# A change to a kernel

A Trainium2 kernel in raw Bass. Each change is traced through the code before it is run; then its result is given, and at the end why.

## The inputs

From the reference program:

~~~python
D_MODEL = 1024
BATCH = 1
SEQ = 256
DEPTH = 2
GLA_HEADS = 4
GLA_VW = D_MODEL // 2
GLA_DV = GLA_VW // GLA_HEADS
GLA_KW = GLA_VW // 2
GLA_DK = GLA_KW // GLA_HEADS
GLA_LORA = 16
GLA_TAU = 16.0
GLA_CHUNK = 64
RWKV_W = D_MODEL - GLA_VW
RWKV_HEAD = 64
RWKV_HEADS = RWKV_W // RWKV_HEAD
RWKV_W_LORA = 32
RWKV_A_LORA = 32
RWKV_G_LORA = 96
RWKV_LNX_EPS = 64e-5
ATT_HEADS = 8
ATT_HEAD = D_MODEL // ATT_HEADS
IDX_HEADS = 8
IDX_DIM = 64
TOPK_MAX = 256
Q_BLOCK = 128
ROPE_THETA = 10000.0
NEG = -1e30
PEER_HEADS = 8
PEER_DKEY = 128
PEER_NKEYS = 128
PEER_N_EXPERTS = PEER_NKEYS * PEER_NKEYS
PEER_TOPK = 16
PEER_TOKEN_BLOCK = 128
DN_ALPHA = (2 * DEPTH) ** 0.25
DN_BETA = (8 * DEPTH) ** -0.25
LN_EPS = 1e-5
N_EVEN = (DEPTH + 1) // 2
N_ODD = DEPTH // 2
GLA_SPLITS = (GLA_KW, GLA_KW, GLA_VW, GLA_VW, GLA_LORA)
RWKV_SPLITS = (RWKV_W, RWKV_W, RWKV_W, RWKV_W_LORA, RWKV_A_LORA, RWKV_G_LORA)
GLA_IN = sum(GLA_SPLITS)
RWKV_IN = sum(RWKV_SPLITS)
F32 = jnp.float32
def setup_inputs(seed=0):
    out = dict(first_inputs(seed))
    for name, value in second_inputs(seed + 1).items():
        if name != "x":
            out[name + "_2"] = value
    return out
def setup_inputs(seed=0):
    import zlib
    import numpy as np
    out = dict(_drawn_inputs(seed))
    spreads = {}
    factors = {'gla_a_b': 3.246,
     'rwkv_w2': 8.0,
     'rwkv_lnx_b': 2.705,
     'norm_mix_g_2': 3.392,
     'conv_b_2': 11.827,
     'conv_ln_g_2': 18.013,
     'conv_ln_b_2': 16.28,
     'hgrn_onorm_g_2': 8.0,
     'norm_xa_g_2': 8.0,
     'norm_mem_g_2': 7.655,
     'router_group_b_2': 64.0,
     'router_expert_b_2': 43.904,
     'final_norm_g_2': 7.858,
     'norm_ffn_g_2': 8.0,
     'router_group_w_2': 3.857,
     'router_expert_w_2': 3.713,
     'moe_w_gate_2': 3.492,
     'moe_w_up_2': 3.306,
     'moe_w_down_2': 3.3}
    for name, (base, spread) in spreads.items():
        noise = np.random.default_rng([zlib.crc32(name.encode()), seed]).standard_normal(out[name].shape)
        drawn = base * np.exp(spread * noise) if base else spread * noise
        out[name] = jnp.asarray(drawn.astype(out[name].dtype))
    for name, factor in factors.items():
        out[name] = (out[name] * factor).astype(out[name].dtype)
    return out
~~~

## The kernel

This version passes the check below. Parts that the changes do not touch are left out, as marked.

~~~python
from contextlib import ExitStack
import numpy as np
import concourse.bass as bass
from concourse import mybir
ALU = mybir.AluOpType
ACT = mybir.ActivationFunctionType
AXX = mybir.AxisListType.X
F32 = mybir.dt.float32
U32 = mybir.dt.uint32
I32 = mybir.dt.int32
F32R = mybir.dt.float32r
P = 128
T = 256
# ... lines 14 to 26 left out
NKEYS = 128
# ... lines 28 to 32 left out
JC = 2
TG = 32
JG = 8
PEER_SLOTS = NKEYS // JC
# ... lines 37 to 111 left out
def two_blocks(nc, x, mem, consts, cols, rows, small, subk, wfix, peer, moe, gtab, ctab, kvtab, out):
    ring_at = -(-nc.sbuf_base // 32) * 32
    ring = nc.alloc_sbuf_tensor("ring", [P, NSLOT, SLOT], F32)
# ... lines 115 to 131 left out
    htab = nc.dram_tensor("hidden_table", (P, NKEYS * T), F32).ap()
# ... lines 133 to 176 left out
    def S(name):
        if name not in sems:
            sems[name] = nc.alloc_semaphore(name)
        return sems[name]
# ... lines 181 to 887 left out
    g_out = [A(4096 * n, NKEYS, TG) for n in range(2)]
    ohI = [A(10240 + 1024 * n, 8, P) for n in range(2)]
    ohJ = [A(12288 + 1024 * n, 8, P) for n in range(2)]
    h_out = [ring[:, 1, 2048 * n:2048 * n + 2048].rearrange("p (j t) -> p j t", j=JG) for n in range(2)]
    g_in = [A(2048 * n, T // TG, JG, TG) for n in range(2)]
    h_in = [A(4096 + 2048 * n, JG, T) for n in range(2)]
# ... lines 894 to 951 left out
    GROUPS = T // 8
    SHARE = TG // 8
    BLOCK = JG // JC
# ... lines 955 to 957 left out
    def groups_at(l, c):
        first, many = GATES_FROM[l], GATES_TO - GATES_FROM[l]
        return [g for g in range(GROUPS) if first + g * many // GROUPS == c]
    half_full = [S(f"half{h}_loaded") for h in range(2 * NSLOT)]
    g_stored = [S(f"g_stored{q}") for q in range(2)]
    h_stored = [S(f"h_stored{q}") for q in range(2)]
# ... lines 964 to 980 left out
    def peer_tensor(pe, l):
# ... lines 982 to 1005 left out
        hb, gb = PEER_SLOTS * l, GROUPS * l
        def experts_h(c):
            if c >= 2:
                pe.wait_ge(S("h_gelu"), hb + c - 1)
            for j in range(JC):
                m = JC * (hb + c) + j
                pe.wait_ge(S("w1_lo"), m + 1)
                for k in range(KD):
                    last = three_passes(pe, ps[:, c % 2, j * T:(j + 1) * T],
                                        (u_hi[m % NB][:, k, :], u_lo[m % NB][:, k, :]),
                                        (xT_hi[:, k, :], xT_lo[:, k, :]), k == 0, k == KD - 1)
                last.then_inc(S("h_mm"), 1)
        def turn_slots():
            pe.wait_ge(S("slots_ready"), 2 * l + 1)
            for n, src in enumerate((slotI, slotJ, slotG)):
                for tt in range(TT):
                    o = (2 * (n % 2) + tt) * P
                    last = pe.transpose(ps[:, 6 + n // 2, o:o + P], src[:, tt, :], ident)
            last.then_inc(S("slots_mm"), 1)
        def gates(g):
            pe.wait_ge(S("g_onehot"), gb + g + 1)
            pe.wait_ge(S("g_gated"), gb + g + 1)
            if g >= 2:
                pe.wait_ge(S("g_ev"), gb + g - 1)
            u = g % 2
            for t in range(8):
                last = pe.matmul(ps[:, 2 + 2 * u + t // 4, t % 4 * P:(t % 4 + 1) * P], ohI[u][:, t, :],
                                 ohJ[u][:, t, :], start=True, stop=True)
            last.then_inc(S("g_mm"), 1)
        def experts_y(c):
            pe.wait_ge(S("coef"), hb + c + 1)
            for j in range(JC):
                m = JC * (hb + c) + j
                pe.wait_ge(S("w2_lo"), m + 1)
                for tt in range(TT):
                    q = slice(tt * P, (tt + 1) * P)
                    for h in range(2):
                        d = slice(512 * h, 512 * h + 512)
                        last = three_passes(pe, bank(4 + 2 * tt + h), (coef_hi[c % 2][:, j, q], coef_lo[c % 2][:, j, q]),
                                            (v_hi[m % NB][:, d], v_lo[m % NB][:, d]),
                                            c == 0 and j == 0, c == PEER_SLOTS - 1 and j == JC - 1)
                last.then_inc(S("y_mm"), 1)
        pe.wait_ge(S("psc_ev"), 8 * l + 8)
        pe.wait_ge(S("x_split"), l + 1)
        for c in range(PEER_SLOTS):
            experts_h(c)
            if c == SLOTS_AT[l]:
                turn_slots()
            for g in groups_at(l, c):
                gates(g)
        pe.wait_ge(S("g_ev"), gb + GROUPS)
        for c in range(PEER_SLOTS):
            experts_y(c)
    def peer_scalar(act, l):
        hb, gb = PEER_SLOTS * l, GROUPS * l
        def round_x():
            act.wait_ge(S("rows_taken"), ROWS_T[f"xtp{l}"] + 4)
            act.copy(xT_hi, xT[:, :, :]).then_inc(S("x_hi"), 1)
        if l == 0:
            round_x()
        for g in range(4):
            act.wait_ge(S("pq_mm"), 4 * l + g + 1)
            act.copy(qTp[:, 2 * g:2 * g + 2, :], bank(4 + g, 2, T)).then_inc(S("pq_ev"), 1)
        if l == 1:
            std_on_scalar(act, "nm", rsm_m)
        for b in range(8):
            tt, c, h4 = b // 4, b // 2 % 2, b % 2
            act.wait_ge(S("psc_mm"), 8 * l + b + 1)
            act.copy(s_sb[:, tt, 8 * c + 4 * h4:8 * c + 4 * h4 + 4, :], bank(b, 4, P)).then_inc(S("psc_ev"), 1)
        if l == 1:
            memory_scalar(act)
            round_x()
        def split_u(c, j):
            m = JC * (hb + c) + j
            if j == 0:
                act.wait_ge(*u_loaded(l, c))
            if c >= 2:
                act.wait_ge(S("h_mm"), m - NB + 1)
            act.copy(u_hi[m % NB], u_raw(c, j)).then_inc(S("w1_hi"), 1)
        def gelu(c):
            q = c // BLOCK
            act.wait_ge(S("h_mm"), JC * (hb + c + 1))
            if c % BLOCK == 0 and q >= 2:
# ... lines 1089 to 1098 stand in the diff
            if g % SHARE == 0 and c >= 2:
                act.wait_ge(g_stored[c % 2], 16 * (4 * l + c // 2))
# ... lines 1101 to 1109 stand in the diff
                act.wait_ge(*v_loaded(l, c))
            if c == 1:
                act.wait_ge(S("h_mm"), JC * (hb + PEER_SLOTS))
            if c >= 2:
                act.wait_ge(S("y_mm"), m - NB + 1)
            act.copy(v_hi[m % NB], v_raw(c, j)).then_inc(S("w2_hi"), 1)
        def round_coef(c):
            act.wait_ge(S("coef_full"), hb + c + 1)
            if c == 1:
                act.wait_ge(S("h_mm"), JC * (hb + PEER_SLOTS))
            if c >= 2:
                act.wait_ge(S("y_mm"), JC * (hb + c - 1))
            at = c % BLOCK * JC
            act.copy(coef_hi[c % 2], h_in[c // BLOCK % 2][:, at:at + JC, :]).then_inc(S("coef_hi"), 1)
        for c in range(2):
            for j in range(JC):
                split_u(c, j)
        for c in range(PEER_SLOTS):
            if c + 2 < PEER_SLOTS:
                split_u(c + 2, 0)
            if c == PEER_SLOTS - 1:
                split_v(0, 0)
                round_coef(0)
                split_v(0, 1)
            gelu(c)
            if c + 2 < PEER_SLOTS:
                split_u(c + 2, 1)
            if c == EXP_AT[l]:
                act.wait_ge(S("gate_in"), l + 1)
                act.activation(bv, bv, ACT.Exp).then_inc(S("gate_exp"), 1)
            for g in groups_at(l, c):
                take_gates(g)
        for c in range(1, PEER_SLOTS):
            split_v(c, 0)
            round_coef(c)
            split_v(c, 1)
        std_on_scalar(act, f"lnf{l}", lnst2[:, :, 14:15])
    def peer_vector(dve, l):
        hb, gb = PEER_SLOTS * l, GROUPS * l
        take_transposed(dve, xT, f"xtp{l}")
        done, spent, paced = 0, 0, False
        def split_x():
            dve.wait_ge(S("x_hi"), l + 1)
            if l == 1:
                dve.wait_ge(S("kv_stored"), 32)
            dve.tensor_tensor(xT_lo, xT[:, :, :], xT_hi.bitcast(F32), ALU.subtract).then_inc(S("x_split"), 1)
        def residue_u():
            nonlocal done
            for j in range(JC):
                m = JC * (hb + done) + j
                dve.wait_ge(S("w1_hi"), m + 1)
                dve.tensor_tensor(u_lo[m % NB], u_raw(done, j), u_hi[m % NB].bitcast(F32), ALU.subtract)\
                   .then_inc(S("w1_lo"), 1)
            done += 1
        def between(work):
            nonlocal spent
            spent += work
            if paced and spent >= 24:
                residue_u()
                spent = 0
        def top16(src, vals, idx, n, work):
            for r in range(2):
                q = slice(8 * r, 8 * r + 8)
                for i in range(n):
                    last = dve.max(vals[:, i, q], src(i))
                    between(work)
                link(last)
                for i in range(n):
                    last = dve.max_index(idx[:, i, q], vals[:, i, q], src(i))
                    between(work)
                if r == 0:
                    link(last)
                    for i in range(n):
                        last = dve.match_replace(src(i), vals[:, i, q], src(i), TAKEN)
                        between(work)
                link(last)
        if l == 1:
            memory_vector(dve)
        else:
            split_x()
# ... lines 1190 to 1235 left out
        dve.wait_ge(S("slots_mm"), l + 1)
        dve.tensor_copy(arena[:, 16384:16896], bank(6))
        dve.tensor_copy(GT, ps[:, 7, 0:T]).then_inc(S("slots_ready"), 1)
        dve.wait_ge(S("slots_ready"), 2 * l + 2)
        def one_hots(g):
            u, t8 = g % 2, slice(8 * g, 8 * g + 8)
            if g >= 2:
                dve.wait_ge(S("g_mm"), gb + g - 1)
            dve.tensor_tensor(ohJ[u], over(K("iota"), 1, 8), along(JT[:, t8], P), ALU.is_equal).then_inc(S("g_j"), 1)
            dve.tensor_tensor(ohI[u], over(K("iota"), 1, 8), along(IT[:, t8], P), ALU.is_equal).then_inc(S("g_onehot"), 1)
        for c in range(PEER_SLOTS):
            for g in groups_at(l, c):
                while done < min(c + 2, PEER_SLOTS):
                    residue_u()
                one_hots(g)
        while done < PEER_SLOTS:
            residue_u()
        def product(c):
            b = c // BLOCK
            if c % BLOCK == 0:
                dve.wait_ge(block_in[b % 2], 32 * (8 * l + b // 2 + 1))
            at = c % BLOCK * JC
            h_ = h_in[b % 2][:, at:at + JC, :].rearrange("p j (c t) -> p j c t", t=TG)
            dve.tensor_tensor(h_, h_, g_in[b % 2][:, :, at:at + JC, :].rearrange("p c j t -> p j c t"), ALU.mult)\
               .then_inc(S("coef_full"), 1)
        def residue_v(c, j):
            m = JC * (hb + c) + j
            dve.wait_ge(S("w2_hi"), m + 1)
            dve.tensor_tensor(v_lo[m % NB], v_raw(c, j), v_hi[m % NB].bitcast(F32), ALU.subtract).then_inc(S("w2_lo"), 1)
        def residue_coef(c):
            at = c % BLOCK * JC
            dve.wait_ge(S("coef_hi"), hb + c + 1)
            dve.tensor_tensor(coef_lo[c % 2], h_in[c // BLOCK % 2][:, at:at + JC, :], coef_hi[c % 2].bitcast(F32),
                              ALU.subtract).then_inc(S("coef"), 1)
        for c in range(PEER_SLOTS):
            product(c)
            residue_v(c, 0)
            residue_coef(c)
            residue_v(c, 1)
        dve.wait_ge(S("y_mm"), JC * PEER_SLOTS * (l + 1))
        for tt in range(TT):
            for h in range(2):
                xs = xtok[:, tt, 512 * h:512 * h + 512]
                last = dve.scalar_tensor_tensor(xs, xs, ALPHA, bank(4 + 2 * tt + h), ALU.mult, ALU.add)
        link(last)
        layer_norm_rows(dve, f"lnf{l}", TT, lambda i: xtok[:, i, :], D, LN_EPS, lnst2)
        dve.wait_ge(S("lnrow_in"), 32 * l + 32)
        link(dve.tensor_tensor(xtok[:, :, :], xtok[:, :, :], over(lnrow[:, 0, :], 1, TT), ALU.mult))
        link(dve.tensor_tensor(xtok[:, :, :], xtok[:, :, :], over(lnrow[:, 1, :], 1, TT), ALU.add))
        dve.sem_inc(S("x_ready"), 1)
    def load_peer(sp, l):
        hb, gb = PEER_SLOTS * l, GROUPS * l
        def load_u(c):
            if c >= 4:
                sp.wait_ge(S("w1_lo"), JC * (hb + c - 3))
            elif c % 2 == 0:
                last = before_peer[l]
                name, count = used[at_seq[last - (last - (3, 0)[c // 2]) % NSLOT]]
                sp.wait_ge(S(name), count)
            sp.dma_start(half_slot(c % 4), peer[hb + c, :, 0:2048]).then_inc(half_full[c % 4], 16)
        def load_v(c):
            if c >= 8:
                sp.wait_ge(S("w2_lo"), JC * (hb + c - 7))
            elif c < 4:
                sp.wait_ge(S("w1_lo"), JC * (hb + PEER_SLOTS - 4 + c + 1))
            elif c < 6:
                for q in range(2):
                    sp.wait_ge(h_stored[q], 16 * (8 * l + 8))
            else:
                sp.wait_ge(S("h_mm"), JC * (hb + PEER_SLOTS))
            sp.dma_start(half_slot(c % 8), peer[hb + c, :, 2048:4096]).then_inc(half_full[c % 8], 16)
        def load_block(b):
            q = b % 2
            if b >= 2:
                sp.wait_ge(S("coef"), hb + BLOCK * (b - 1))
            else:
                for n in range(2):
                    sp.wait_ge(g_stored[n], 16 * (4 * l + 4))
            sp.wait_ge(h_stored[q], 16 * (8 * l + b // 2 + 1))
            sp.dma_start(g_in[q].rearrange("p c j t -> p c (j t)"),
# ... lines 1316 to 1325 stand in the diff
            load_v(c)
        for c in range(PEER_SLOTS):
            if c + 8 < PEER_SLOTS:
                load_v(c + 8)
            if c % BLOCK == BLOCK - 1 and c // BLOCK + 2 < PEER_SLOTS // BLOCK:
                load_block(c // BLOCK + 2)
    def select_pool(pool, l):
        tv5 = tv.rearrange("p (a c h) k -> p a c h k", a=TT, c=2)
        tif5 = tif.rearrange("p (a c h) k -> p a c h k", a=TT, c=2)
        for tt in range(TT):
            pool.wait_ge(S("keys_best"), TT * l + tt + 1)
            for h in range(8):
                last = pool.tensor_tensor(cand[:, tt, h, :].rearrange("p (a b) -> p a b", a=TOPK),
                                          along(tv5[:, tt, 0, h, :], TOPK), over(tv5[:, tt, 1, h, :], 1, TOPK), ALU.add)
            last.then_inc(S("sums"), 1)
        for n in range(4):
            pool.wait_ge(S("key_marked"), 4 * l + n + 1)
            o4 = oneh[n % 2].rearrange("p (h k) a -> p h k a", h=8)
            pool.tensor_tensor(o4, o4, over(tif5[:, n // 2, n % 2], 2, TOPK), ALU.mult).then_inc(S("key_picked"), 1)
    def gate_one_hots(pool, l):
        gb = GROUPS * l
        pool.wait_ge(S("slots_ready"), 2 * l + 2)
        for g in range(GROUPS):
            u = g % 2
            pool.wait_ge(S("g_j"), gb + g + 1)
            pool.tensor_tensor(ohJ[u], ohJ[u], along(GT[:, 8 * g:8 * g + 8], P), ALU.mult).then_inc(S("g_gated"), 1)
    q_raw, qi_raw, kv_raw = A(0, TT, D), A(2048, TT, 512), A(3072, TT, 328)
    q_rot, rotA, rotB = A(3776, TT, D), A(5824, D), A(6848, D)
    qT, qi_rot, qiT = A(7872, 8, T), A(9920, TT, 512), A(10944, 4, T)
    k_rot, kT, ki_rot, kiT = A(11968, TT, P), A(12224, T), A(12480, TT, P), A(12736, T)
    wis = A(12992, TT, 8)
    relu_s = A(13008, TT * 8, T)
    score, selm, negm = A(17104, TT, T), A(17616, TT, T), A(18128, TT, T)
    logit, pT = A(18640, 8, T), A(20688, 2, 8 * P)
    m8, hmax, hsum = A(22736, TT, 8), A(22752, 8), A(22760, 8)
    oT = A(0, 8, T)
    lnst3 = A(22800, TT, 16)
    def odd_tensor(pe):
        pe.wait_ge(S("x_ready"), 2)
        pe_transpose_tokens(pe, xtok, "xto")
        pe.wait_ge(S("rows_taken"), ROWS_T["xto"] + 4)
        for n, (name, w) in enumerate((("oqi", 512), ("okv", 328), ("oq0", 512), ("oq1", 512))):
            chunk_wait(pe, SEQ[name])
            for tt in range(TT):
                last = pe_tokens(pe, slot(name, w), 0, w, xT, tt, 2 * ((n + 2) % 4) + tt)
            last.then_inc(S("odd_tensor"), 1)
        pe.wait_ge(S("odd_vector"), ODD_DVE["oi_rot"])
        for tt in range(TT):
            for i in range(4):
                o = (2 * (i % 2) + tt) * P
                last = pe.transpose(ps[:, 4 + i // 2, o:o + P], qi_rot[:, tt, i * P:(i + 1) * P], ident)
        for n, src in enumerate((k_rot, ki_rot)):
            for tt in range(TT):
                o = (2 * n + tt) * P
                last = pe.transpose(ps[:, 6, o:o + P], src[:, tt, :], ident)
        last.then_inc(S("odd_tensor"), 1)
        pe.wait_ge(S("odd_vector"), ODD_DVE["oi_ev"])
        pe.wait_ge(S("odd_scalar"), ODD_ACT["oin_ev"] + 3)
        for tt in range(TT):
            for p in range(2):
                q = slice(64 * p, 64 * p + 64)
                for i in range(4):
                    last = pe.matmul(ps[:, 4 * tt + 2 * p + i // 2, (i % 2) * T:(i % 2 + 1) * T],
                                     qiT[q, i, tt * P:(tt + 1) * P], kiT[q, :], start=True, stop=True)
            last.then_inc(S("odd_tensor"), 1)
        pe.wait_ge(S("odd_scalar"), ODD_ACT["os_ev"] + 1)
        pe.wait_ge(S("odd_vector"), ODD_DVE["oq_rot"])
        pe_transpose_tokens(pe, q_rot, "oqt")
        pe.wait_ge(S("rows_taken"), ROWS_T["oqt"] + 4)
        for tt in range(TT):
            for h in range(8):
                last = pe.matmul(ps[:, 4 * tt + h // 2, (h % 2) * T:(h % 2 + 1) * T], qT[:, h, tt * P:(tt + 1) * P], kT,
                                 start=True, stop=True)
            last.then_inc(S("odd_tensor"), 1)
        for tt in range(TT):
            pe.wait_ge(S("odd_vector"), ODD_DVE["op"] + 4 * tt)
            for st in range(tt + 1):
                for h in range(8):
                    last = pe.transpose(ps[:, 2 * st + h // 4, (h % 4) * P:(h % 4 + 1) * P],
                                        logit[:, h, st * P:(st + 1) * P], ident)
            last.then_inc(S("odd_tensor"), 1)
            pe.wait_ge(S("odd_vector"), ODD_DVE["opt_ev"] + 4 * tt)
# ... lines 1408 to 1554 left out
    def mix2_tensor(pe):
# ... lines 1556 to 1633 left out
        pe.wait_ge(S("h_out"), 1)
# ... lines 1635 to 1638 left out
        pe.wait_ge(S("h_out"), 2)
# ... lines 1640 to 1704 left out
    def mix2_vector(dve):
# ... lines 1706 to 1807 left out
        dve.tensor_tensor(o_h, o_h, gsil, ALU.mult).then_inc(S("h_out"), 1)
# ... lines 1809 to 1811 left out
        last.then_inc(S("h_out"), 1)
# ... lines 1813 to 1935 left out
    cnt, upto, before, over_, nth = (A(R_AT + 456 + 32 * n, 32) for n in range(5))
# ... lines 1937 to 2277 left out
    def load_moe(sp):
        base = SEQ["moe"]
        def load(n, of):
            s = (base + n) % NSLOT
            sp.dma_start(ring[:, s, :], of).then_inc(full[s], 16)
# ... lines 2283 to 2288 left out
        for n, (kind, b) in enumerate(CHUNKS):
            if n < NSLOT:
                name, count = used[at_seq[base + n - NSLOT]]
                sp.wait_ge(S(name), count)
            else:
                sp.wait_ge(S("mo_lo"), UNIT_NO[CHUNKS[n - NSLOT] + (3,)] + 1)
            if b == NEXP and not spare:
                sp.wait_ge(S("tables"), 1)
                spare += [sp.value_load(eq_i[0:1, q:q + 1], min_val=0, max_val=NEXP - 1) for q in range(3)]
# ... lines 2298 to 2301 left out
    def store(sp):
        sp.wait_ge(S("out_ready"), 1)
        sp.dma_start(out.rearrange("(a p) d -> p a d", p=P), fo).then_inc(S("stored"), 16)
        sp.wait_ge(S("stored"), 16)
    def load_fixed(sp, first, last):
        for n in range(first, last):
            peer_done = [l for l in range(2) if 0 <= n - after_peer[l] < NSLOT]
            for l in peer_done:
                sp.wait_ge(S("w2_lo"), JC * (PEER_SLOTS * l + PEER_SLOTS - 6 + 2 * (n - after_peer[l])))
            if n >= NSLOT and not peer_done:
                name, count = used[at_seq[n - NSLOT]]
                sp.wait_ge(S(name), count)
            name = at_seq[n]
            s = SMALL_CHUNK.get(name, SLOT)
            sp.dma_start(ring[:, n % NSLOT, 0:s], wfix[FIX.index(name), :, 0:s]).then_inc(full[n % NSLOT], 16)
    with block_ctx as block:
        @block.sync
        def _(sp):
            load_fixed(sp, 0, after_peer[0])
            load_peer(sp, 0)
            load_fixed(sp, after_peer[0], after_peer[1])
            load_peer(sp, 1)
            load_fixed(sp, after_peer[1], SEQ["moe"])
            load_moe(sp)
            store(sp)
# ... lines 2327 to 2372 left out
def kernel(**inputs):
# ... lines 2374 to 2424 left out
    peer = np.empty((2, PEER_SLOTS, P, SLOT), np.float32)
    u = g["peer_u"].reshape(2, NKEYS, PEER_SLOTS, JC, KD, P)
    peer[..., :SLOT // 2] = u.transpose(0, 2, 5, 3, 4, 1).reshape(2, PEER_SLOTS, P, SLOT // 2)
    v = g["peer_v"].reshape(2, NKEYS, PEER_SLOTS, JC, D)
    peer[..., SLOT // 2:] = v.transpose(0, 2, 1, 3, 4).reshape(2, PEER_SLOTS, P, SLOT // 2)
# ... lines 2430 to 2435 left out
    arrays = {"x": g["x"][0], "mem": g["mem_2"][0], "consts": shape_constants(),
              "cols": np.ascontiguousarray(colpack), "rows": np.ascontiguousarray(rowpack),
              "small": small, "subk": np.ascontiguousarray(subk), "wfix": wfix,
              "peer": peer.reshape(2 * PEER_SLOTS, P, SLOT), "moe": moe.reshape(NEXP * 3, P, SLOT)}
    nc = _bacc.Bacc("TRN2", target_bir_lowering=False, num_devices=1)
    aps = {n: nc.dram_tensor(f"in_{n}_dram", a.shape, F32, kind="ExternalInput").ap() for n, a in arrays.items()}
    gtab = nc.dram_tensor("gate_table", (T // TG, P, NKEYS * TG), F32).ap()
# ... lines 2443 to 2445 left out
    two_blocks(nc, out=out, gtab=gtab, ctab=ctab, kvtab=kvtab, **aps)
    r = _run(nc, [{f"in_{n}_dram": a for n, a in arrays.items()}], core_ids=[0])
    return r.results[0]["out_0_dram"].reshape(1, T, D)
~~~

## The check

Each version is built for the chip and then run in the instruction-level simulator with its race detector on. The run must end, and the outputs must be finite and agree with the reference within bounds. A version can fail by a data race, a semaphore race, a deadlock, NaN or inf, wrong values, a read of memory that it has not written, or a refusal by the build. The simulator fills memory that was never written with NaN and refuses most reads of bytes that still belong to an earlier tile.

## Change 1, to the kernel above

~~~diff
--- before.py
+++ after.py
@@ -1089,10 +1089,6 @@
                 act.wait_ge(h_stored[q % 2], 16 * (8 * l + q // 2))
             at = c % BLOCK * JC
             act.activation(h_out[q % 2][:, at:at + JC, :], bank(c % 2, JC, T), ACT.Gelu).then_inc(S("h_gelu"), 1)
-            if c % BLOCK == BLOCK - 1:
-                act.wait_ge(S("h_gelu"), hb + c + 1)
-                act.dma_start(htab[:, JG * T * q:JG * T * (q + 1)], h_out[q % 2].rearrange("p j t -> p (j t)"))\
-                   .then_inc(h_stored[q % 2], 16)
         def take_gates(g):
             c = g // SHARE
             act.wait_ge(S("g_mm"), gb + g + 1)
@@ -1101,9 +1097,6 @@
             u, at = g % 2, g % SHARE * 8
             act.copy(g_out[c % 2][:, :, at:at + 8].rearrange("p j t -> p t j"),
                      ps[:, 2 + 2 * u:4 + 2 * u, :].rearrange("p b (t j) -> p (b t) j", t=4)).then_inc(S("g_ev"), 1)
-            if g % SHARE == SHARE - 1:
-                act.wait_ge(S("g_ev"), gb + g + 1)
-                act.dma_start(gtab[c], g_out[c % 2].rearrange("p j t -> p (j t)")).then_inc(g_stored[c % 2], 16)
         def split_v(c, j):
             m = JC * (hb + c) + j
             if j == 0:
@@ -1316,10 +1309,27 @@
                          gtab[:, :, JG * TG * b:JG * TG * (b + 1)].rearrange("c p x -> p c x")).then_inc(block_in[q], 16)
             sp.dma_start(h_in[q].rearrange("p j t -> p (j t)"), htab[:, JG * T * b:JG * T * (b + 1)])\
               .then_inc(block_in[q], 16)
+        def store_h(q):
+            sp.wait_ge(S("h_gelu"), hb + BLOCK * (q + 1))
+            sp.dma_start(htab[:, JG * T * q:JG * T * (q + 1)], h_out[q % 2].rearrange("p j t -> p (j t)"))\
+              .then_inc(h_stored[q % 2], 16)
+        def store_gates(c):
+            sp.wait_ge(S("g_ev"), gb + SHARE * (c + 1))
+            sp.dma_start(gtab[c], g_out[c % 2].rearrange("p j t -> p (j t)")).then_inc(g_stored[c % 2], 16)
+        def store_of(c):
+            if c % BLOCK == BLOCK - 1:
+                store_h(c // BLOCK)
+            for g in groups_at(l, c):
+                if g % SHARE == SHARE - 1:
+                    store_gates(g // SHARE)
         for c in range(PEER_SLOTS):
             load_u(c)
+            if c >= 6:
+                store_of(c - 6)
         load_v(0)
         load_v(1)
+        for c in range(PEER_SLOTS - 6, PEER_SLOTS):
+            store_of(c)
         load_block(0)
         load_block(1)
         for c in range(2, 8):
~~~

### Trace

1. The hunks, in order.
 - In `gelu(c)`, the block for `c % BLOCK == BLOCK - 1` goes: a wait on `h_gelu` and the ACT-queue store of `h_out[q % 2]` to `htab`, which raises `h_stored[q % 2]` by 16.
 - In `take_gates(g)`, the block for `g % SHARE == SHARE - 1` goes: a wait on `g_ev` and the ACT-queue store of `g_out[c % 2]` to `gtab[c]`, which raises `g_stored[c % 2]` by 16.
 - In `load_peer`, `store_h`, `store_gates` and `store_of` appear on SP. `store_of(c - 6)` follows `load_u(c)` for c >= 6. `store_of(58)` to `store_of(63)` follow `load_v(1)` and precede `load_block(0)`.

2. Constants: `PEER_SLOTS` = 128 / 2 = 64. `BLOCK` = 8 / 2 = 4. `GROUPS` = 256 / 8 = 32. `SHARE` = 32 / 8 = 4. So each layer has 16 h stores and 8 gate stores. `hb` is 64·l and `gb` is 32·l.

3. Are all stores still issued exactly once? The first loop covers `store_of(0)` (c = 6) through `store_of(57)` (c = 63), and the tail covers 58 to 63. `store_h(q)` runs at c = 4q + 3, for q = 0 to 15. Gate stores follow `groups_at`, the same enumeration that ACT uses. Counts per layer are 8·16 on each `h_stored` and 4·16 on each `g_stored`, which match the waits `16 * (8 * l + 8)` and `16 * (4 * l + 4)`. No count is lost.

4. Do the moved reads wait for their writers? `store_h(q)` waits for `h_gelu` >= hb + 4(q + 1). For q = 0 that is hb + 4, after `gelu(3)`; for q = 15 it is hb + 64, after `gelu(63)`. `store_gates(c)` waits for `g_ev` >= gb + 4(c + 1), after the fourth group of the share. Both counters are raised by the ACT instructions that write those bytes, so the reads are ordered. The removed waits have direct replacements on SP. The names `h_out`, `g_out`, `htab`, `gtab` and `groups_at` are all in the enclosing scope. The operands are the same DRAM and SBUF access patterns, and SP issues HWDGE copies as ACT does.

5. Is the reuse of `h_out` and `g_out` still guarded? `gelu(8)` (q = 2) still waits for `h_stored[0]` >= 16·(8l + 1), which is store 0. `take_gates` still waits for `g_stored[c % 2]` >= 16·(4l + c // 2). The full multiple of 16 from one store at a time means that its data has been read. The next store on the same semaphore cannot be issued before the refill that waited for the previous one. That closes the overlap question.

6. Can a middle trip stall? Take `gelu(12)` (q = 3). It waits for store 1, whose trip is `store_of(7)`, after `load_u(13)`. `load_u(13)` waits for `w1_lo` >= 2(hb + 10), slots 0 to 9. Slot 9 was rounded by ACT in trip 7, before `gelu(12)`, and its residue is DVE work that `gelu(12)` does not hold. In the other direction, ACT trip 12 starts with `split_u(14, 0)`, which needs `load_u(14)`, placed behind `store_of(7)`. No cycle forms here.

7. Gate reuse: the first group of share s is 4s, and it needs the store of share s - 2, whose last group is 4s - 5. If that group falls in trip t, the store follows `load_u(t + 6)`, which needs residues through slot t + 2. ACT rounds slot t + 2 in trip t, before its gates. DVE reaches that residue no later than its first group beyond trip t. With ACT held before group 4s, `g_ev` lets PE reach at most gates(4s + 1) and `g_mm` lets DVE reach at most one_hots(4s + 3). Whether that suffices depends on `GATES_FROM` and `GATES_TO`, which are left out. Nothing is concluded from it.

8. Now the tail of SP, with l = 0. `load_v(0)` waits for `w1_lo` >= 2·61 and `load_v(1)` for 2·62; both are met after ACT trips 58 and 59 and the DVE residues. `store_of(59)` needs `h_gelu` >= 60, met after `gelu(59)`. `store_of(63)` satisfies 63 % 4 == 3, so it calls `store_h(15)`, which executes `sp.wait_ge(S("h_gelu"), hb + BLOCK * (q + 1))` = 64.

9. Who brings `h_gelu` to 64? Only `gelu(63)`. What precedes it on ACT? In trip 63 the code runs:
 `if c == PEER_SLOTS - 1:` `split_v(0, 0)`, `round_coef(0)`, `split_v(0, 1)`, and only then `gelu(c)`.
 `split_v(0, 0)` needs the load from `load_v(0)`, already issued. `round_coef(0)` begins with `act.wait_ge(S("coef_full"), hb + c + 1)`, which is `coef_full` >= 1.

10. Who raises `coef_full`? `product(0)` on DVE, after `dve.wait_ge(block_in[b % 2], 32 * (8 * l + b // 2 + 1))`, which is `block_in[0]` >= 32. Both increments of 16 come from the two DMAs of `load_block(0)`. That call follows `for c in range(PEER_SLOTS - 6, PEER_SLOTS): store_of(c)` on the same SP stream. SP is held at `store_h(15)` and never reaches it.

11. The cycle: SP waits for `gelu(63)`. `gelu(63)` sits behind ACT's `round_coef(0)`. `round_coef(0)` waits for `product(0)`. `product(0)` waits for `load_block(0)`, which is behind SP's wait.

12. Could an escape exist? Did `load_block(0)` already require the last h store? Its waits are `g_stored[n]` >= 64 for both n and `h_stored[0]` >= 16·(0 + 1), that is, store 0 only. So the removed ACT placement let it issue before `gelu(63)`. `load_block(1)` likewise asks only for store 1. Each engine's semaphore waits block its own stream in program order, so no reordering passes `store_h(15)`. Earlier semaphore values cannot help: in layer 0 `h_gelu` stops at 63 and `coef_full` at 0.

13. The remaining places: `load_v(4)` and `load_v(5)` wait for `h_stored` >= 128, which includes store 15, but they lie beyond the block. Layer 1 would form the same cycle with hb = 64.

14. Weighing: the stores carry adequate data waits, and no new race shows on the printed lines. The gate timing of step 7 stays open, but its failure would also be a stall. The cycle of step 11 uses fixed trip numbers and holds on every schedule, in layer 0. The forecast is that the run stops with SP, ACT and DVE waiting on each other, and PE behind them.

Verdict before the run: it deadlocks (chance of passing: 2 in 100).

### Result

The version deadlocked.

~~~text
DeadlockException: Deadlock detected!
simulate(): machine quiescent with 20 timeline(s) still parked — deadlock:
  core 0 I-10616: parked on SemWait { wait: SyncWait { sync_type: semaphore, id: 125, ant_name: Some("coef"), wait_mode: sem_ge_imm, wait_value: Some(1), wait_reg: None }, receive_overhead_ns: 12 }
  core 0 I-1276: parked on SemWait { wait: SyncWait { sync_type: semaphore, id: 143, ant_name: Some("x_ready"), wait_mode: sem_ge_imm, wait_value: Some(2), wait_reg: None }, receive_overhead_ns: 8 }
  core 0 I-2255: parked on SemWait { wait: SyncWait { sync_type: semaphore, id: 186, ant_name: Some("coef_full"), wait_mode: sem_ge_imm, wait_value: Some(1), wait_reg: None }, receive_overhead_ns: 8 }
  core 0 I-23318: parked on SemWait { wait: SyncWait { sync_type: semaphore, id: 116, ant_name: Some("block0_loaded"), wait_mode: sem_ge_imm, wait_value: Some(32), wait_reg: None }, receive_overhead_ns: 7 }
[cut]
~~~

## Trying a fix

Step 11's cycle. The message shows `coef_full` >= 1 (ACT), `block0_loaded` >= 32 (DVE, likely `block_in[0]`), `coef` >= 1 (PE); SP's wait is cut. `load_block(0)` must precede `store_h(15)`, yet follow every gate store; hence only `store_of(63)` moves, behind both block loads.

~~~diff
--- before.py
+++ after.py
@@ -1329,8 +1329,9 @@
         load_v(0)
         load_v(1)
-        for c in range(PEER_SLOTS - 6, PEER_SLOTS):
+        for c in range(PEER_SLOTS - 6, PEER_SLOTS - 1):
             store_of(c)
         load_block(0)
         load_block(1)
+        store_of(PEER_SLOTS - 1)
         for c in range(2, 8):
             load_v(c)
~~~

`load_block(0)` now needs only stores through trip 62, so `coef_full` rises and `gelu(63)` runs before `store_h(15)`. The original also needed all gate stores before trip 63's `round_coef(0)`, so no group can lie in trip 63. Store 15 still precedes `load_v(4)`, and counts stay 128 and 64. The remaining risk is gate timing in layer 1, which the deadlock hid; residues seem to keep pace, so passing is likely. Chance of passing: 90 in 100.

The patched version passed the check.

The pass confirms the cure in the simulator, layer 1 included; the patched version was not run on a chip. All stores stay on SP; the only thing given up is that store 15 now queues behind both block loads. `load_block(0)` and `load_block(1)` ask only for stores 0 and 1 from `h_stored`, so no order is lost. That `block0_loaded` is `block_in[0]` was a guess at a left-out line, marked "likely". `load_peer` serves both layers, so no other place needs mending.

## Why change 1 failed

The deciding rule comes from the code: a semaphore wait holds everything behind it on its own engine's stream. Before the change ACT issued the last h store itself, after `gelu(63)`, so SP was free to go on to the block loads.

A chip would be harmed too: the Trainium skill's page on debugging hangs lists unsatisfiable semaphore waits as a cause. Not run there.

The trace in hindsight. The forecast was right, by the real cause; steps 9 to 11 decided it. Step 7 left the gate pacing open because `GATES_FROM` and `GATES_TO` are left out. The patched version keeps that pacing, with the six-slot lag for trips 0 to 57, so its pass settles this for the simulator. Step 13's repeat in layer 1 was not run, since layer 0 stops first.

To carry over. When instructions and their semaphore waits move to another engine's stream, check for each moved wait whether its producer needs, directly or through other engines, an instruction that now stands behind that wait in the same stream.
